# A change to a kernel

A Trainium2 kernel in Tile. Each change is traced through the code before it is run; then its result is given, and at the end why.

## The inputs

From the reference program:

~~~python
D_MODEL = 1024
BATCH = 1
SEQ = 1024
DEPTH = 1
A_HEADS = 8
A_HEAD_DIM = 64
A_WIDTH = A_HEADS * A_HEAD_DIM
IDX_HEADS = 8
IDX_DIM = 32
INDEX_TOPK = 256
SPARSE_Q_BLOCK = 64
N_BUCKETS = 32
MAX_DISTANCE = 128
B_HEADS = 4
B_KEY_DIM = 64
B_VAL_DIM = 128
B_KEY_WIDTH = B_HEADS * B_KEY_DIM
B_WIDTH = B_HEADS * B_VAL_DIM
GATE_RANK = 16
GATE_TEMP = 16.0
GLA_CHUNK = 64
MIX_WIDTH = A_WIDTH + B_WIDTH
PROJ_SPLITS = (A_WIDTH, A_WIDTH, A_WIDTH,
               IDX_HEADS * IDX_DIM, IDX_DIM, IDX_HEADS,
               B_KEY_WIDTH, B_KEY_WIDTH, B_WIDTH,
               GATE_RANK, B_WIDTH)
PROJ_WIDTH = 3 * A_WIDTH + IDX_HEADS * IDX_DIM + IDX_DIM + IDX_HEADS + 2 * B_KEY_WIDTH + B_WIDTH + GATE_RANK + B_WIDTH
N_GROUPS = 4
EXPERTS_PER_GROUP = 8
N_EXPERTS = N_GROUPS * EXPERTS_PER_GROUP
EXPERT_TOPK = 2
D_EXPERT = 256
EPS = 1e-6
kernel_name = "hymba_dsa_gla_hier_moe_layer"
_drawn_inputs = setup_inputs
def setup_inputs(seed: int = 0) -> dict:
    key = jax.random.key(seed)
    ks = jax.random.split(key, 20)
    f32 = jnp.float32
    nrm = lambda k, shape, scale: jax.random.normal(k, shape, f32) * scale
    return {
        "x": nrm(ks[0], (BATCH, SEQ, D_MODEL), 1.0),
        "norm1_g": 1.0 + nrm(ks[1], (DEPTH, D_MODEL), 0.01),
        "w_in": nrm(ks[2], (DEPTH, D_MODEL, PROJ_WIDTH), D_MODEL ** -0.5),
        "q_norm_g": 1.0 + nrm(ks[3], (DEPTH, A_HEAD_DIM), 0.01),
        "k_norm_g": 1.0 + nrm(ks[4], (DEPTH, A_HEAD_DIM), 0.01),
        "rel_bias": nrm(ks[5], (N_BUCKETS, A_HEADS), 0.5),
        "gla_gate_w2": nrm(ks[6], (DEPTH, GATE_RANK, B_KEY_WIDTH), GATE_RANK ** -0.5),
        "gla_gate_b": nrm(ks[7], (DEPTH, B_KEY_WIDTH), 0.1),
        "gla_out_norm_g": 1.0 + nrm(ks[8], (DEPTH, B_VAL_DIM), 0.01),
        "w_out": nrm(ks[9], (DEPTH, MIX_WIDTH, D_MODEL), MIX_WIDTH ** -0.5),
        "norm2_g": 1.0 + nrm(ks[10], (DEPTH, D_MODEL), 0.01),
        "w_router_group": nrm(ks[11], (DEPTH, D_MODEL, N_GROUPS), D_MODEL ** -0.5),
        "b_router_group": nrm(ks[12], (DEPTH, N_GROUPS), 0.01),
        "w_router_expert": nrm(ks[13], (DEPTH, D_MODEL, N_EXPERTS), D_MODEL ** -0.5),
        "b_router_expert": nrm(ks[14], (DEPTH, N_EXPERTS), 0.01),
        "w_exp_gate": nrm(ks[15], (DEPTH, N_EXPERTS, D_MODEL, D_EXPERT), D_MODEL ** -0.5),
        "w_exp_up": nrm(ks[16], (DEPTH, N_EXPERTS, D_MODEL, D_EXPERT), D_MODEL ** -0.5),
        "w_exp_down": nrm(ks[17], (DEPTH, N_EXPERTS, D_EXPERT, D_MODEL), D_EXPERT ** -0.5),
    }
def setup_inputs(seed=0):
    import zlib
    import numpy as np
    out = dict(_drawn_inputs(seed))
    spreads = {}
    factors = {'norm1_g': 2.768,
     'q_norm_g': 8.0,
     'k_norm_g': 8.0,
     'gla_out_norm_g': 4.208,
     'norm2_g': 3.089,
     'b_router_group': 4.868,
     'b_router_expert': 4.497}
    for name, (base, spread) in spreads.items():
        noise = np.random.default_rng([zlib.crc32(name.encode()), seed]).standard_normal(out[name].shape)
        drawn = base * np.exp(spread * noise) if base else spread * noise
        out[name] = __import__('jax').numpy.asarray(drawn.astype(out[name].dtype))
    for name, factor in factors.items():
        out[name] = (out[name] * factor).astype(out[name].dtype)
    return out
~~~

## The kernel

This version passes the check below. Parts that the changes do not touch are left out, as marked.

~~~python
from contextlib import ExitStack
from itertools import chain
from statistics import NormalDist
import numpy as np
import concourse.bass as bass
import concourse.tile as tile
from concourse import mybir
from concourse._compat import with_exitstack
F32 = mybir.dt.float32
F32R = mybir.dt.float32r
F16 = mybir.dt.float16
BF = mybir.dt.bfloat16
I32 = mybir.dt.int32
U8 = mybir.dt.uint8
AF = mybir.ActivationFunctionType
OP = mybir.AluOpType
AX = mybir.AxisListType
PSUM = bass.MemoryType.PSUM
DRAM = bass.MemoryType.DRAM
P = 128
S = 1024
D = 1024
NT = S // P
KC = D // P
EPS = 1e-6
QA, KA, VA, IQ, GLR, QB, KB, VB, RG = 0, 512, 1024, 1536, 2856, 1832, 2088, 2344, 2872
TOPK = 256
TARGET = 252.0
NSEARCH = 7
NEG = -1e30
MARK = -3e38
OUTSIDE = -2e38
MARK_T = -2.5e38
CAP = 96
NE = 32
WBUFS = 9
XBUFS = 2
MT = 1
H2 = 2
STEPS = (4, 9, 24, 45, 46)
SPLIT0 = "GVGGGGGG"
AHEAD = (1, 5)
SLT = 3
DEEP = 2
RING = (4, 8)
YBUFS = 1
FIRST = 1
LASTK = 4
LASTD = 512
SPLIT1 = "VVVVVVGV"
AFTER = (4, 5, 6, 7)
OPER = 22
OPO = 1
SLOPE = ((), (1.0, 0.0), (1.0, 0.0), (1.0, 0.0))
ROOM = (2.2, 2.8, 3.3, 3.3)
OROOM = (0, 0, 0, 6000, 6000, 6000, 6000, 6000, 0)
H2T = 1
GBUFS = 9
LOG_FLOOR = -21.0 * 16.0
LEVELS = (64, 32, 16, 8)
BUCKET_START = [0, 1, 2, 3, 4, 5, 6, 7, 8, 9, 10, 11, 12, 13, 14, 15, 16, 19, 21, 24, 27, 31, 35, 40, 46, 52, 59,
                67, 77, 87, 99, 113]
CF_ZQ = 0
CF_CS = CF_ZQ + 6
CF_TOK = CF_CS + 6
CF_IOTA8 = CF_TOK + NT
CF_FILL = CF_IOTA8 + 8
CF_STEP = CF_FILL + NT
CF_IDENT = CF_STEP + 4
CF_EPS = CF_IDENT + P
CF_N = CF_EPS + 2
CH_TRI = 0
CH_ONE = P
CH_IOTA = 2 * P
CH_N = CH_IOTA + NE
def constants():
    cf = np.zeros((P, CF_N), np.float32)
    dist = np.maximum(255 - np.arange(384), 0)
    bucket = np.searchsorted(np.array(BUCKET_START), dist, side="right") - 1
    cb = np.zeros((P, 384), np.float32)
    cb[bucket, np.arange(384)] = 1.0
    cb[31] -= 1.0
    nd = NormalDist()
    for j in range(6):
        for p in range(P):
            n = (j + 2) * P + p + 1
            z = nd.inv_cdf(1.0 - TARGET / (n + 0.5))
            cf[p, CF_ZQ + j] = z
            cf[p, CF_CS + j] = 1.0 / (n * nd.pdf(z))
    ar = np.arange(P)
    cf[:, CF_TOK:CF_TOK + NT] = ar[:, None] + P * np.arange(NT)[None]
    cf[:, CF_IOTA8:CF_IOTA8 + 8] = np.arange(8)[None]
    cf[:, CF_FILL:CF_FILL + NT] = CAP - 1 - ar[:, None] - P * np.arange(NT)[None]
    cf[:, CF_STEP:CF_STEP + 4] = 32.0 * np.arange(4)[None]
    cf[:, CF_IDENT:CF_IDENT + P] = np.eye(P)
    cf[:, CF_EPS:CF_EPS + 2] = EPS, 64 * EPS
    ch = np.zeros((P, CH_N), np.float32)
    ch[:, CH_TRI:CH_TRI + P] = ar[:, None] < ar[None]
    ch[:, CH_ONE:CH_ONE + P] = 1.0
    ch[:, CH_IOTA:CH_IOTA + NE] = np.arange(NE)[None]
    cm = np.zeros((P, 5, P), np.float32)
    s, t = ar[:, None], ar[None]
    for i, h in enumerate(LEVELS):
        cm[:, i] = (s // (2 * h) == t // (2 * h)) & (s % (2 * h) < h) & (t % (2 * h) >= h)
    cm[:, 4] = (s // 8 == t // 8) & (s <= t)
    return np.concatenate([cf, ch, cm.reshape(P, 5 * P), cb], axis=1)
@with_exitstack
def layer(ctx, tc, x, norm1_g, w_in, q_norm_g, k_norm_g, rel_bias, gla_gate_w2, gla_gate_b, gla_out_norm_g, w_out,
          norm2_g, w_router_group, b_router_group, w_router_expert, b_router_expert, w_exp_gate, w_exp_up,
          w_exp_down, con, out, dbg={}):
    nc = tc.nc
    V, A, G, T = nc.vector, nc.scalar, nc.gpsimd, nc.tensor
    def dump(name, ap):
        if name in dbg:
            nc.sync.dma_start(dbg[name], ap)
    def f32(ap):
        return ap.bitcast(F32)
    A.preload_act_table_set("natural_log_exp_and_others")
    const = ctx.enter_context(tc.tile_pool(name="const", bufs=1, side="left"))
    p_psum = ExitStack()
    psum = p_psum.enter_context(tc.tile_pool(name="psum", bufs=2, space=PSUM))
    n_mm, n_tp = 3, 2
    dram = ctx.enter_context(tc.tile_pool(name="dram", bufs=1, space=DRAM))
    def ps_pj():
        return psum.tile([P, 512], F32, tag="pj", name="pj", bufs=2)
    def ps_tp():
        return psum.tile([P, 4, P], F32, tag="tp", name="tp", bufs=n_tp)
    def ps_mm():
        return psum.tile([P, 512], F32, tag="mm", name="mm", bufs=n_mm)
    def ps_po():
        return psum.tile([P, 512], F32, tag="po", name="po", bufs=1)
    def rsqrt(pool, y, ss, scale, bias, n, eng=None):
        e = eng or V
        u = pool.tile([P, n], F32, name="rs_u", tag=f"rs_u{n}")
        w = pool.tile([P, n], F32, name="rs_w", tag=f"rs_w{n}")
        A.activation(w, ss, AF.Ln, scale=scale, bias=eps[bias])
        A.activation(w, w, AF.Exp, scale=-0.5)
        e.tensor_scalar(u, ss, -0.5 * scale, -0.5 * bias, op0=OP.mult, op1=OP.add)
        if n == 1 and not eng:
            V.scalar_tensor_tensor(u, w, u, w, op0=OP.mult, op1=OP.mult)
        else:
            e.tensor_tensor(u, u, w, op=OP.mult)
            e.tensor_tensor(u, u, w, op=OP.mult)
        if eng:
            e.tensor_scalar(u, u, 1.5, None, op0=OP.add)
            e.tensor_tensor(y, w, u, op=OP.mult)
        else:
            V.scalar_tensor_tensor(y, u, 1.5, w, op0=OP.add, op1=OP.mult)
    cf = const.tile([P, CF_N], F32, name="cf")
    nc.sync.dma_start(cf, con[:, :CF_N])
    ident = cf[:, CF_IDENT:CF_IDENT + P]
    eps = {EPS: cf[:, CF_EPS:CF_EPS + 1], 64 * EPS: cf[:, CF_EPS + 1:CF_EPS + 2]}
    ch = const.tile([P, CH_N], F16, name="ch")
    g1 = const.tile([P, KC], F32, name="g1")
    gvo = const.tile([P, 1], F32, name="gvo")
    gb = const.tile([P, 2], F32, name="gb")
    rb = const.tile([32, 8], F32, name="rb")
    gqk = const.tile([P, 1], F32, name="gqk")
    gk_ = const.tile([P, 1], F32, name="gk_")
    rstd = const.tile([P, NT], F32, name="rstd")
    nrstd = const.tile([P, NT], F32, name="nrstd")
    ssq = const.tile([P, NT], F32, name="ssq")
    small = const
    h2d = dram.tile([S, D + NE], F32, name="h2d")
    skew = dram.tile([8, P, 384], F32, name="skew")
    mixd = [dram.tile([P, KC, P], F32, name=f"mixd{t}") for t in range(NT)]
    rtp = ctx.enter_context(tc.tile_pool(name="rtp", bufs=1, side="left"))
    sel = rtp.tile([P, NT, NE], F16, name="sel")
    gates_k = rtp.tile([P, NT, NE], F32, name="gates_k")
    p_mask = ExitStack()
    mkp = p_mask.enter_context(tc.tile_pool(name="mkp", bufs=1, side="left"))
    gm = mkp.tile([P, 5, P], U8, name="gm")
    w2 = mkp.tile([16, 256], F32, name="w2")
    glr = mkp.tile([P, NT, 16], F32, name="glr")
    maskb = mkp.tile([P, NT * (NT + 1) // 2 * P], BF, name="maskb")
    def mask(t, a=0, b=None):
        o = t * (t + 1) // 2 * P
        return maskb[:, o + a:o + ((t + 1) * P if b is None else b)]
    p_h = ExitStack()
    hp = p_h.enter_context(tc.tile_pool(name="hp", bufs=NT, side="right"))
    wp = p_h.enter_context(tc.tile_pool(name="wp", bufs=WBUFS, side="right"))
    hT = []
    p2 = ExitStack()
    gqp = p2.enter_context(tc.tile_pool(name="gqp", bufs=10, side="right"))
    p1 = ExitStack()
    scp = p1.enter_context(tc.tile_pool(name="scp", bufs=1, side="left"))
    acc = {t: scp.tile([P, (t + 1) * P], F32, name=f"acc{t}") for t in range(2, NT)}
    p1b = ExitStack()
    idp = p1b.enter_context(tc.tile_pool(name="idp", bufs=2, side="left"))
    p1c = ExitStack()
    w1p = p1c.enter_context(tc.tile_pool(name="w1p", bufs=1, side="right"))
    def load_w(pieces, pool=None, width=384):
        wh, wl = [], []
        for kk in range(0, KC, 2):
            raw = wp.tile([P, 2, 384], F32, tag="wr", name="wr", bufs=3)[:, :, :width]
            o = 0
            for c, n in pieces:
                nc.sync.dma_start(raw[:, :, o:o + n],
                                  w_in[0, kk * P:(kk + 2) * P, c:c + n].rearrange("(k p) c -> p k c", p=P))
                o += n
            for k in range(2):
                a = (pool or wp).tile([P, width], F32R, tag=f"wh{kk + k}" if pool else "wh", name="wh")
                b = (pool or wp).tile([P, width], F32R, tag=f"wl{kk + k}" if pool else "wl", name="wl")
                A.activation(a, raw[:, k], AF.Copy)
                (V if pool else G).tensor_tensor(b, raw[:, k], f32(a), op=OP.subtract)
                wh.append(a)
                wl.append(b)
        return wh, wl
    def project_steps(t, w, done, width=384):
        wh, wl = w
        ps = ps_pj()
        for k in range(KC):
            hh, hl = hT[t][:, 0, k], hT[t][:, 1, k]
            for i, (x_, y_) in enumerate(((hh, wh), (hh, wl), (hl, wh))):
                T.matmul(ps[:, :width], x_, y_[k], start=(k == 0 and i == 0), stop=(k == KC - 1 and i == 2))
                if k == KC - 1 and i == 2:
                    done(ps)
                yield width * 0.43
    def project(t, w, width=384):
        out_ = []
        for _ in project_steps(t, w, out_.append, width):
            pass
        return out_[0]
    def prepare(t):
        xt = idp.tile([P, D], F32, name="xt", tag="big", bufs=3)
        nc.sync.dma_start(xt, x[0, t * P:(t + 1) * P])
        hT.append(hp.tile([P, 2, KC, P], F32R, name="hT", tag="hT"))
        sq = idp.tile([P, D], BF, name="sq", tag="sq", bufs=1)
        for hf in range(2):
            tp = ps_tp()
            for k in range(4):
                T.transpose(tp[:, k], xt[:, (hf * 4 + k) * P:(hf * 4 + k + 1) * P], ident)
            hi, lo = (hT[t][:, i, hf * 4:hf * 4 + 4] for i in range(2))
            xs = idp.tile([P, 4, P], F32, name="xs", tag="xs")
            V.tensor_tensor(xs, tp, g1[:, hf * 4:hf * 4 + 4, None].to_broadcast([P, 4, P]), op=OP.mult)
            A.activation(hi, xs, AF.Copy)
            V.tensor_tensor(lo, xs, f32(hi), op=OP.subtract)
        c = slice(t, t + 1)
# ... lines 239 to 254 left out
    k4T = idp.tile([P, S], F32R, name="k4T", bufs=1)
    iww = idp.tile([P, NT, 8], F32, name="iww", bufs=1)
    q4Ts = {}
    prs = {}
    def index_evac(t, pj):
        pr = prs[t] = idp.tile([P, 312], F32, name="pr", tag="pr")
        A.activation(pr, pj[:, :312], AF.Copy, scale=rstd[:, t:t + 1])
        V.tensor_scalar(iww[:, t], pr[:, 288:296], 0.0625, None, op0=OP.mult)
    def index_operands(t):
        pr = prs[t]
        k4 = idp.tile([P, 2, 2, 32], F32R, name="k4", tag="k4")
# ... lines 266 to 274 left out
        q4 = idp.tile([P, 8, 2, 2, 32], F32R, name="q4", tag="q4", bufs=1)
# ... lines 276 to 280 left out
        q4T = idp.tile([P, 8, P], F32R, name="q4T", tag="q4T", bufs=3)
# ... lines 282 to 288 left out
    def score_steps(t):
        q4T = q4Ts[t]
        L = (t + 1) * P
        for h in range(8):
            rl = idp.tile([P, S], F32, name="rl", tag="big", bufs=3)
# ... lines 294 to 307 left out
    def qkv_load(p):
        c = p * P
        return load_w([(QB + c, P), (KB + c, P), (VB + 2 * c, P)])
    def vr_load(p):
        c = p * P
        return load_w([(VB + 2 * c + P, P), (RG + 2 * c, 2 * P)])
    def evac_qkv(p, t, pj):
        gq[p, t] = gqp.tile([P, 384], F32, name="gq", tag="gq", bufs=GBUFS)
        A.activation(gq[p, t], pj[:, :384], AF.Copy, scale=rstd[:, t:t + 1])
    def evac_vr(p, t, pj):
        g = pools["gvp"].tile([P, 384], F32, name="gv", tag="gv", bufs=GBUFS)
        gv[p, t] = g
        A.activation(g[:, :P], pj[:, :P], AF.Copy, scale=rstd[:, t:t + 1])
        e = g[:, P:]
        A.activation(e, pj[:, P:384], AF.Exp, scale=nrstd[:, t:t + 1])
        A.activation(e, e, AF.Ln, bias=1.0)
        A.activation(e, e, AF.Exp, scale=-1.0)
        V.scalar_tensor_tensor(e, pj[:, P:384], rstd[:, t:t + 1], e, op0=OP.mult, op1=OP.mult)
    def project_qkv(p, t, w):
        evac_qkv(p, t, project(t, w))
    def project_vr(p, t, w):
        evac_vr(p, t, project(t, w))
    for t in range(2, NT):
        prepare(t)
    craw = idp.tile([P, CH_N + 5 * P], F32, name="craw", tag="big", bufs=3)
# ... lines 333 to 335 left out
    def filler():
# ... lines 337 to 343 left out
        pools["gvp"] = p2.enter_context(tc.tile_pool(name="gvp", bufs=1, side="right"))
# ... lines 345 to 360 left out
    with tc.manual_schedule(engines={mybir.EngineType.PE}):
        fill = filler()
        complete = 3
        for t in range(2, NT):
            while complete < t:
                complete = max(complete, next(fill)[1])
            for room in score_steps(t):
                while room > 0:
                    ns, c = next(fill)
                    room -= ns
                    complete = max(complete, c)
        for _ in fill:
            pass
    gvp = pools["gvp"]
    bsk = wp.tile([P, 2, 384], F32, tag="wr", name="bsk", bufs=3)
# ... lines 376 to 383 left out
    glp = p2.enter_context(tc.tile_pool(name="glp", bufs=1, side="right"))
    srp = p1.enter_context(tc.tile_pool(name="srp", bufs=2, side="left"))
    st = {n: srp.tile([P, 6], F32, name="st_" + n, bufs=1) for n in
          "s1 s2 mean sd v c lo hi clo chi num den w tmp".split()}
    gei = srp.tile([P, 6], I32, name="gei", bufs=1)
    lti = srp.tile([P, 6], I32, name="lti", bufs=1)
    for t in range(2, NT):
        j = t - 2
        m = t * P
        jk = srp.tile([P, S], F32, name="jk", tag="jk")
        A.activation(jk[:, :m], acc[t][:, :m], AF.Copy, accum_out=st["s1"][:, j:j + 1])
        jk = srp.tile([P, S], F32, name="jk", tag="jk")
# ... lines 396 to 410 left out
    def search(it):
        for t in range(2, NT):
            j = t - 2
            jk = srp.tile([P, S], F32, name="jk", tag="jk")
# ... lines 415 to 439 left out
    nbad = const.tile([P, 1], F32, name="nbad")
    def search_end():
# ... lines 442 to 448 left out
        zero = srp.tile([P, P], F32, name="zero", tag="zero", bufs=1)
# ... lines 450 to 456 left out
    def make_mask(t):
        j = t - 2
        L = (t + 1) * P
        m8 = srp.tile([P, 8], F32, name="m8", tag="m8")
        k8 = srp.tile([P, 8], F32, name="k8", tag="k8")
        kp = srp.tile([P, 8], I32, name="kp", tag="kp")
        b1 = srp.tile([P, S], F32, name="b1", tag="jk")
# ... lines 464 to 469 left out
        b2 = srp.tile([P, S], F32, name="b2", tag="jk")
        V.match_replace(b2[:, :L], k8, b1[:, :L], MARK)
        V.tensor_scalar(mask(t), b2[:, :L], MARK_T, -NEG, op0=OP.is_gt, op1=OP.mult)
    st_s = [glp.tile([P, P], F32, name=f"st_s{p}") for p in range(2)]
    at = [glp.tile([P, 2, 2, P], F32, name=f"at{i}") for i in range(1)]
    for a in at:
        G.memset(a, 0.0)
    def halves(ap, h):
        v = ap.rearrange("p a t -> p (a t)").rearrange("p (n s) -> p n s", s=2 * h)
        return v[:, :, :h], v[:, :, h:]
    def by_head():
        return [ps_mm()[:, :2 * P].rearrange("p (i t) -> p i t", i=2) for _ in range(2)]
    stage, gla_out = {}, {}
    def run(g):
        for _ in g:
            pass
    def weave(main, fill):
        room = 0
        for ns in main:
            room += ns
            while room > 0:
                ns = next(fill, None)
                if ns is None:
                    room = 0
                    break
                room -= ns
    def gla1(p, u):
        ts = (2 * u, 2 * u + 1)
# ... lines 498 to 501 left out
        qk = glp.tile([P, 4, P], F32, name="qk", tag="qk", bufs=2)
# ... lines 503 to 507 left out
        glT = glp.tile([16, 2, P], F32, name="glT", tag="glT")
# ... lines 509 to 512 left out
        zb = glp.tile([P, 2, P], F32, name="zb", tag="zb")
        l = glp.tile([P, 2, P], F32, name="l", tag="l")
# ... lines 515 to 521 left out
        b = glp.tile([P, 2, P], F32, name="b", tag="b")
        bc = glp.tile([P, 2, P], F32, name="bc", tag="bc")
# ... lines 524 to 526 left out
        dd = glp.tile([P, 6, 2, P], F32, name="dd", tag="dd", bufs=2)
# ... lines 528 to 537 left out
        en = glp.tile([P, 2, P], F32, name="en", tag="en", bufs=2)
        A.activation(en, dd[:, 5], AF.Exp, scale=-0.0625)
        A.activation(dd, dd, AF.Exp, scale=0.0625)
        eb = glp.tile([P, 2, P], F32, name="eb", tag="eb", bufs=2)
        A.activation(eb, b, AF.Exp, scale=0.0625)
        el = glp.tile([P, 2], F32, name="el", tag="el", bufs=2)
# ... lines 544 to 555 left out
    def gla2(p, u):
# ... lines 557 to 575 left out
        kt = glp.tile([P, 2, P], F32, name="kt", tag="kt")
        A.activation(kt, tk[:, 0:2], AF.Copy)
        yield 400
        po = by_head()
# ... lines 580 to 595 left out
        ms = glp.tile([P, 4], F32, name="ms", tag="ms")
        sq = glp.tile([P, P], F32, name="gsq", tag="gsq")
# ... lines 598 to 601 left out
        o = glp.tile([P, 4, P], F32, name="o", tag="qk", bufs=2).rearrange("p (i h) d -> p i h d", i=2)
# ... lines 603 to 606 left out
        def finish():
            tp = ps_tp()
            for i in range(2):
                for h in range(2):
                    T.transpose(tp[:, 2 * i + h], o[:, i, h], ident)
            oT = glp.tile([P, 4, P], F32, name="oT", tag="qk", bufs=2)
            A.activation(oT, tp, AF.Copy, scale=gvo)
            for i, t in enumerate(ts):
                nc.sync.dma_start(mixd[t][:, 4 + 2 * p:6 + 2 * p], oT[:, 2 * i:2 * i + 2])
        gla_out[p] = finish
    run(gla1(0, 0))
    search(0)
    search(1)
    w = qkv_load(1)
    run(gla1(0, 1))
    for u in range(4):
        run(gla2(0, u))
        project_qkv(1, 2 * u, w)
        project_qkv(1, 2 * u + 1, w)
        if u < 2:
            search(2 * u + 2)
            search(2 * u + 3)
            run(gla1(0, u + 2))
        elif u == 2:
            search(6)
            search_end()
            run(gla1(1, 0))
    gla_out.pop(0)()
    run(gla1(1, 1))
    make_mask(2)
    make_mask(3)
    make_mask(4)
    w = vr_load(1)
    for t in range(4):
        project_vr(1, t, w)
    for t in range(5, NT):
        make_mask(t)
    nb16 = const.tile([P, 1], F16, name="nb16")
    V.tensor_copy(nb16, nbad)
    pf = ps_pj()
    T.matmul(pf[0:1, 0:1], nb16, ch[:, CH_ONE:CH_ONE + 1], start=True, stop=True)
    flag = const.tile([1, 1], I32, name="flag")
    V.tensor_copy(flag, pf[0:1, 0:1])
    rv = nc.vector.value_load(flag[0:1, 0:1], min_val=0, max_val=6 * P)
    with tc.If(rv > 0):
        for t in range(2, NT):
            m8 = srp.tile([P, 8], F32, name="fm8", tag="m8")
            for i in range(TOPK // 8):
                V.max(m8, acc[t])
                V.match_replace(acc[t], m8, acc[t], MARK)
            V.tensor_scalar(mask(t), acc[t], MARK_T, -NEG, op0=OP.is_gt, op1=OP.mult)
    p1.close()
    p_att = ExitStack()
    ap1 = p_att.enter_context(tc.tile_pool(name="ap1", bufs=1, side="left"))
    kT = [ap1.tile([P, 2, S], F32R, name="kT0", tag="kT0"), None]
    va = [ap1.tile([P, NT, P], F32, name="va0", tag="va0"), None]
    bts = {}
    def load_bias(p, pool):
        bts[p] = pool.tile([P, 2, 256], F32, name="bt", tag="bt")
        for i in range(2):
            src = bass.AP(tensor=skew.tensor, offset=skew.offset + (2 * p + i) * P * 384 + 127,
                          ap=[[383, P], [1, 256]])
            nc.sync.dma_start(bts[p][:, i], src)
    def a_load(p):
        return load_w([(QA + p * P, P), (KA + p * P, P), (VA + p * P, P)])
    qparts, qk2s = {}, {}
    def attention_norm(p, t, pj):
        qk = ap1.tile([P, 4, 64], F32, name="aqk", tag="aqk")
        A.activation(qk.rearrange("p h d -> p (h d)"), pj[:, :256], AF.Copy, scale=rstd[:, t:t + 1])
        A.activation(va[p % 2][:, t], pj[:, 256:384], AF.Copy, scale=rstd[:, t:t + 1])
        sq = ap1.tile([P, 4, 64], F32, name="asq", tag="asq")
        A.activation(sq, qk, AF.Square)
        sm = ap1.tile([P, 4], F32, name="asm", tag="asm")
        V.tensor_reduce(sm, sq, axis=AX.X, op=OP.add)
        rsqrt(ap1, sm, sm, 1.0 / 64, EPS, 4)
        qk2 = qk2s[p, t] = ap1.tile([P, 4, 2, 64], F32, name="qk2", tag="qk2")
        V.tensor_tensor(qk2, qk[:, :, None, :].to_broadcast([P, 4, 2, 64]),
                        sm[:, :, None, None].to_broadcast([P, 4, 2, 64]), op=OP.mult)
    def attention_operands(p, t):
        qk2 = qk2s.pop((p, t))
        tp = ps_po().rearrange("p (a t) -> p a t", a=4) if OPO else ps_tp()
        for h in range(4):
            T.transpose(tp[:, h], qk2[:, h].rearrange("p a d -> p (a d)"), ident)
        qp = ap1.tile([P, 2, 2, P], F32R, name="qp", tag="qp", bufs=8)
        qparts[p, t] = qp
        A.activation(qp[:, 0], tp[:, 0:2], AF.Copy, scale=gqk)
        V.scalar_tensor_tensor(qp[:, 1], tp[:, 0:2], gqk, f32(qp[:, 0]), op0=OP.mult, op1=OP.subtract)
        dst = kT[p % 2][:, :, t * P:(t + 1) * P]
        A.activation(dst, tp[:, 2:4], AF.Copy)
        V.tensor_tensor(dst[64:128], tp[64:128, 2:4], f32(dst[64:128]), op=OP.subtract)
    def attention_projections(p):
        w = a_load(p)
        for t in range(NT):
            for n, ns in enumerate(project_steps(t, w, lambda ps: attention_norm(p, t, ps))):
                yield ns
                if qk2s and n == OPER:
                    attention_operands(*list(qk2s)[0])
                    yield 440
    def gla_fill(w):
        for t in range(4, NT):
            yield from project_steps(t, w, lambda ps: evac_vr(1, t, ps))
        load_bias(0, ap1)
        yield from attention_projections(0)
    def gla_main():
        for u in range(4):
            for ns in gla2(1, u):
                yield ns * ROOM[u]
            if u < 2:
                yield from gla1(1, u + 2)
    manual = ExitStack()
    manual.enter_context(tc.manual_schedule(engines={mybir.EngineType.PE}))
    fill = gla_fill(w)
    weave(gla_main(), fill)
    run(fill)
    gla_out.pop(1)()
    p2.close()
    ap2 = p_att.enter_context(tc.tile_pool(name="ap2", bufs=1, side="left"))
    kT[1] = ap2.tile([P, 2, S], F32R, name="kT1")
    va[1] = ap2.tile([P, NT, P], F32, name="va1")
    atp = p_att.enter_context(tc.tile_pool(name="atp", bufs=2, side="left"))
    def scores(p, t, i):
        L = (t + 1) * P
        near = min(L, 256)
        far = L - near
        qp = qparts[p, t]
        cb = atp.tile([P, 256], F32, name="cb", tag="cb")
        G.tensor_tensor(cb[:, :near], bts[p][:, i, 256 - near:], mask(t, far, L), op=OP.add)
        z = atp.tile([P, S], F32, name="z", tag="z", bufs=3)
        mx = atp.tile([P, 4], F32, name="mx", tag="mx", bufs=4)
        mn, j = 3e38, 0
        for c, n in key_chunks(t):
            ps = ps_mm()
            T.matmul(ps[:, :n], qp[:, 0, i], kT[p % 2][:, i, c:c + n], start=True, stop=False)
            T.matmul(ps[:, :n], qp[:, 1, i], kT[p % 2][:, i, c:c + n], start=False, stop=True)
            for a, b, add in ((c, min(c + n, far), mask(t)), (max(c, far), c + n, None)):
                if a < b:
                    add_ = mask(t, a, b) if add is not None else cb[:, a - far:b - far]
                    V.tensor_tensor_reduce(z[:, a:b], ps[:, a - c:b - c], add_, 1.0, mn, OP.add, OP.min,
                                           mx[:, j:j + 1])
                    mn, j = mx[:, j:j + 1], j + 1
        A.activation(z[:, :L], z[:, :L], AF.Exp, bias=mn, scale=-1.0, accum_out=mx[:, 3:4])
        V.reciprocal(mx[:, 3:4], mx[:, 3:4])
        V.tensor_scalar(z[:, :L], z[:, :L], mx[:, 3:4], None, op0=OP.mult)
        return z
    def transpose_probs(t, z):
        pt = atp.tile([P, NT, P], F32, name="pt", tag="pt", bufs=3)
        for kb in range(0, t + 1, 4):
            n = min(4, t + 1 - kb)
            tp = ps_tp()
            for j in range(n):
                T.transpose(tp[:, j], z[:, (kb + j) * P:(kb + j + 1) * P], ident)
            if kb == 0:
                A.activation(pt[:, kb:kb + n], tp[:, :n], AF.Copy)
            else:
                V.tensor_copy(pt[:, kb:kb + n], tp[:, :n])
        return pt
    def values(p, t, pts):
        po = ps_po()
        for kb in range(t + 1):
            for i in range(2):
                T.matmul(po[64 * i:64 * i + 64, :P], va[p % 2][:, kb, i * 64:i * 64 + 64], pts[i][:, kb],
                         start=(kb == 0), stop=(kb == t))
        oa = atp.tile([P, P], F32, name="oa", tag="oa")
        A.activation(oa, po[:, :P], AF.Copy)
        nc.sync.dma_start(mixd[t][:, p], oa)
    def attend(sequence, before=None):
        for now in sequence + [None]:
            zs, pts = [], []
            for i in range(2):
                if now:
                    zs.append(scores(*now, i))
                    yield
                if before:
                    pts.append(transpose_probs(before[1], before[2][i]))
                    yield
            if before:
                values(*before[:2], pts)
                yield
            before = now and (*now, zs)
    def attention_main():
        tail = None
        steps = attend([(p, t) for p in range(3) for t in range(NT)] + [(3, t) for t in reversed(range(NT))])
        return steps
    main = attention_main()
    slot = [2] + [5] * 31 + [3]
    for p in range(1, 4):
        fill = attention_projections(p)
        load_bias(p, atp)
        for t in range(NT):
            n = slot[(p - 1) * NT + t]
            room = 0
            for _ in range(n):
                next(main)
                room += (24 * 384 * 0.43 + 440) / n * (SLOPE[p][0] - SLOPE[p][1] * t)
                while room > 0:
                    ns = next(fill, None)
                    if ns is None:
                        break
                    room -= ns
        run(fill)
    attention_operands(3, NT - 1)
    p_h.close()
    p_mx = ExitStack()
    mxp = p_mx.enter_context(tc.tile_pool(name="mxp", bufs=2, side="right"))
    woh, wol, p6s = {}, {}, []
    for c in (1, 0):
        p6s.append(ExitStack())
        wop = p6s[-1].enter_context(tc.tile_pool(name=f"wop{c}", bufs=1, side="right"))
        for k in range(KC):
            woh[k, c] = wop.tile([P, 512], F32R, name=f"woh{k}_{c}")
            wol[k, c] = wop.tile([P, 512], F32R, name=f"wol{k}_{c}")
    g2b = mxp.tile([P, D], F32, name="g2b", bufs=1)
    g2 = mxp.tile([P, KC], F32, name="g2", bufs=1)
    wr = mxp.tile([P, KC, 36], F32, name="wr", bufs=1)
    rbias = mxp.tile([P, 36], F32, name="rbias", bufs=1)
    for k in range(KC):
        wraw = mxp.tile([P, D], F32, name="wraw", tag="xt2", bufs=XBUFS)
        nc.sync.dma_start(wraw, w_out[0, k * P:(k + 1) * P])
        for c in range(2):
            half = wraw[:, c * 512:c * 512 + 512]
            A.activation(woh[k, c], half, AF.Copy)
            (G if k % 3 == 2 else V).tensor_tensor(wol[k, c], half, f32(woh[k, c]), op=OP.subtract)
    nc.sync.dma_start(g2b, norm2_g.to_broadcast([P, D]))
    with nc.allow_non_contiguous_dma("small parameter"):
        nc.sync.dma_start(g2, norm2_g[0].rearrange("(k p) -> p k", p=P))
        nc.sync.dma_start(wr[:, :, 0:4], w_router_group[0].rearrange("(k p) g -> p k g", p=P))
        nc.sync.dma_start(wr[:, :, 4:36], w_router_expert[0].rearrange("(k p) g -> p k g", p=P))
    nc.sync.dma_start(rbias[:, 0:4], b_router_group.to_broadcast([P, 4]))
    nc.sync.dma_start(rbias[:, 4:36], b_router_expert.to_broadcast([P, NE]))
    V.tensor_tensor(wr, wr, g2[:, :, None].to_broadcast([P, KC, 36]), op=OP.mult)
    tri, one = ch[:, CH_TRI:CH_TRI + P], ch[:, CH_ONE:CH_ONE + P]
    lacc = rtp.tile([P, 8, 4, 2, 3], F32, name="lacc")
    count = rtp.tile([P, NE], F16, name="count")
    pos = rtp.tile([P, NT, NE], F32, name="pos")
    ne = rtp.tile([P, NE], F32, name="ne")
    mine = rtp.tile([P, NE], I32, name="mine")
    idx = rtp.tile([P, NE], I32, name="idx")
    def positions(j, t):
        pl = ps_mm()
        T.matmul(pl[:, 64:64 + NE], tri, sel[:, t], start=True, stop=(j == 0))
        if j:
            T.matmul(pl[:, 64:64 + NE], one, count, start=False, stop=True)
        return pl
    def list_slots(j, t, pl, free):
        slot = mxp.tile([P, NE], F32, name="slot", tag="slot", bufs=1)
        V.scalar_tensor_tensor(slot, free, cf[:, CF_FILL + j:CF_FILL + j + 1], pl[:, 64:64 + NE], op0=OP.mult,
                               op1=OP.add)
        ge = mxp.tile([P, 4, NE], F16, name="lge", tag="lge", bufs=1)
        V.tensor_tensor(ge, slot[:, None, :].to_broadcast([P, 4, NE]),
                        cf[:, CF_STEP:CF_STEP + 4, None].to_broadcast([P, 4, NE]), op=OP.is_ge)
        low = mxp.tile([P, NE], F16, name="low", tag="low", bufs=1)
        V.scalar_tensor_tensor(slot, ge[:, 1], -32.0, slot, op0=OP.mult, op1=OP.add)
        V.scalar_tensor_tensor(slot, ge[:, 2], -32.0, slot, op0=OP.mult, op1=OP.add)
        V.tensor_scalar(low, slot, 1000.0, None, op0=OP.min)
        return ge, low
    def list_places(low):
        bb = mxp.tile([P, NE, 32], F16, name="bb", tag="bb", bufs=1)
        V.tensor_tensor(bb, low[:, :, None].to_broadcast([P, NE, 32]),
                        ch[:, None, CH_IOTA:CH_IOTA + 32].to_broadcast([P, NE, 32]), op=OP.is_equal)
        return bb
    def list_products(pl, bb, aa):
        plv = pl[:, 128:320].rearrange("p (b i s g) -> p b i s g", b=8, i=4, s=2)
        for b in range(8):
            T.matmul(plv[:, b], bb[:, 4 * b:4 * b + 4].rearrange("p e l -> p (e l)"),
                     aa[:, :, :, 4 * b:4 * b + 4].rearrange("p s g i -> p i s g"), start=True, stop=True)
        return plv
    def extend_count(j, t):
        if j:
            V.tensor_tensor(count, count, sel[:, t], op=OP.add)
        else:
            V.tensor_copy(count, sel[:, t])
    def extend_lists(j, t):
        pl = positions(j, t)
        extend_count(j, t)
        free = mxp.tile([P, NE], F32, name="free", tag="free", bufs=1)
        V.tensor_scalar(free, sel[:, t], -1.0, 1.0, op0=OP.mult, op1=OP.add)
        ge, low = list_slots(j, t, pl, free)
        V.tensor_copy(pos[:, t], pl[:, 64:64 + NE])
        bb = list_places(low)
        V.tensor_scalar(ge, ge, cf[:, CF_TOK + t:CF_TOK + t + 1], None, op0=OP.mult)
        aa = mxp.tile([P, 2, 3, NE], F16, name="aa", tag="aa", bufs=1)
        V.tensor_tensor(aa[:, 1], ge[:, 0:3], ge[:, 1:4], op=OP.subtract)
        V.tensor_tensor(aa[:, 0], aa[:, 1], sel[:, t, None, :].to_broadcast([P, 3, NE]), op=OP.mult)
        V.tensor_tensor(aa[:, 1], aa[:, 1], aa[:, 0], op=OP.subtract)
        yield
        plv = list_products(pl, bb, aa)
        if j:
            V.tensor_tensor(lacc, lacc, plv, op=OP.add)
        else:
            V.tensor_copy(lacc, plv)
    xts, mixed, halves = {}, {}, 0
    def project_out(t):
        xt = xts[t] = mxp.tile([P, D], F32, name="xt2", tag="xt2", bufs=XBUFS)
        nc.sync.dma_start(xt, x[0, t * P:(t + 1) * P])
        mt = mxp.tile([P, KC, P], F32, name="mt", tag="mt", bufs=MT)
        mixed[t] = nc.sync.dma_start(mt, mixd[t])
        mhl = []
        for hf in range(2):
            m = mxp.tile([P, 2, 4, P], F32R, name="mhl", tag="mhl", bufs=2)
            A.activation(m[:, 0], mt[:, 4 * hf:4 * hf + 4], AF.Copy)
            (G if hf else V).tensor_tensor(m[:, 1], mt[:, 4 * hf:4 * hf + 4], f32(m[:, 0]), op=OP.subtract)
            mhl.append(m)
        for c in range(2):
            ps = ps_pj()
            cols = xt[:, c * 512:c * 512 + 512]
            for k in range(KC):
                m = mhl[k // 4]
                for i, (lhs, w) in enumerate(((m[:, 0], woh), (m[:, 0], wol), (m[:, 1], woh))):
                    T.matmul(ps, lhs[:, k % 4], w[k, c], start=(k == 0 and i == 0),
                             stop=(k == KC - 1 and i == 2))
                    if i == 2 and k == KC - 1:
                        nonlocal halves
                        halves += 1
                        n = 256 if c and t == order[-1] else 512
                        for a in range(0, 512, n):
                            V.tensor_tensor(cols[:, a:a + n], ps[:, a:a + n], cols[:, a:a + n], op=OP.add)
                        if c:
                            nc.sync.dma_start(out[0, t * P:(t + 1) * P], xt)
                    yield
    def transposed(x2, h2T, c, n):
        tp = ps_tp()
        for k in range(n):
            T.transpose(tp[:, k], x2[:, (c + k) * P:(c + k + 1) * P], ident)
        A.activation(h2T[:, c:c + n], tp[:, :n], AF.Copy)
    def router(pr, h2T, ks):
        for k in ks:
            T.matmul(pr[:, :36], h2T[:, k], wr[:, k], start=(k == 0), stop=(k == KC - 1))
    def route_tiles():
        h2T = mxp.tile([P, KC, P], F32, name="h2T", tag="h2T", bufs=H2T)
        h2 = mxp.tile([P, D + NE], F32, name="h2", tag="h2", bufs=H2)
        sm = mxp.tile([P, 16], F32, name="sm", tag="sm")
        lg = mxp.tile([P, 40], F32, name="lg", tag="lg")
        G.memset(lg[:, 4:8], OUTSIDE)
        return h2T, h2, sm, lg
    def select(t, pr, sm, lg):
        V.scalar_tensor_tensor(lg[:, 0:4], pr[:, 0:4], sm[:, 0:1], rbias[:, 0:4], op0=OP.mult, op1=OP.add)
        V.scalar_tensor_tensor(lg[:, 8:40], pr[:, 4:36], sm[:, 0:1], rbias[:, 4:36], op0=OP.mult, op1=OP.add)
        m8 = mxp.tile([P, 8], F32, name="gm8", tag="gm8")
        V.max(m8, lg[:, 0:8])
        V.memset(m8[:, 1:8], -MARK)
        mr = mxp.tile([P, 8], F32, name="mr", tag="mr")
        V.match_replace(mr, m8, lg[:, 0:8], MARK)
        V.tensor_scalar(mr, mr, MARK_T, NEG, op0=OP.is_gt, op1=OP.mult)
        em = mxp.tile([P, 4, 8], F32, name="em", tag="em")
        V.tensor_tensor(em, lg[:, 8:40].rearrange("p (g e) -> p g e", g=4), mr[:, 0:4, None].to_broadcast([P, 4, 8]),
                        op=OP.add)
        emf = em.rearrange("p g e -> p (g e)")
        k8 = mxp.tile([P, 8], F32, name="gk8", tag="gk8")
        V.max(k8, emf)
        V.memset(k8[:, 2:8], -MARK)
        mr2 = mxp.tile([P, NE], F32, name="mr2", tag="mr2")
        V.match_replace(mr2, k8, emf, MARK)
        V.tensor_scalar(sel[:, t], mr2, MARK_T, None, op0=OP.is_lt)
        return m8, k8, emf
    def exponentials(m8, k8, emf, lg, sm):
        V.tensor_scalar(sm[:, 3:4], k8[:, 0:1], -1.0, None, op0=OP.mult)
        V.tensor_scalar(sm[:, 1:2], m8[:, 0:1], -1.0, None, op0=OP.mult)
        eg = mxp.tile([P, 4], F32, name="eg", tag="eg")
        ex = mxp.tile([P, NE], F32, name="ex", tag="ex")
        A.activation(ex, emf, AF.Exp, bias=sm[:, 3:4])
        A.activation(eg[:, 0:2], k8[:, 0:2], AF.Exp, bias=sm[:, 3:4], accum_out=sm[:, 4:5])
        A.activation(eg, lg[:, 0:4], AF.Exp, bias=sm[:, 1:2], accum_out=sm[:, 2:3])
        return ex
    def route(t):
        x2 = xts[t]
        h2T, h2, sm, lg = route_tiles()
        for hf in range(2):
            half = slice(512 * hf, 512 * hf + 512)
            transposed(x2, h2T, 4 * hf, 4)
            A.activation(h2[:, half], x2[:, half], AF.Square, accum_out=sm[:, 6 + hf:7 + hf])
            yield
        V.tensor_tensor(sm[:, 0:1], sm[:, 6:7], sm[:, 7:8], op=OP.add)
        pr = ps_mm()
        router(pr, h2T, range(KC))
        rsqrt(mxp, sm[:, 0:1], sm[:, 0:1], 1.0 / D, EPS, 1)
        m8, k8, emf = select(t, pr, sm, lg)
        V.scalar_tensor_tensor(h2[:, :D], x2, sm[:, 0:1], g2b, op0=OP.mult, op1=OP.mult)
        ex = exponentials(m8, k8, emf, lg, sm)
# ... lines 985 to 989 left out
    def finish_route(j, t):
# ... lines 991 to 1003 left out
        junk = mxp.tile([P, D], F32, name="junk", tag="xt2", bufs=XBUFS)
# ... lines 1005 to 1007 left out
        w = mxp.tile([P, 1], F32, name="rs_wl", tag="rs_wl", bufs=1)
        u = mxp.tile([P, 1], F32, name="rs_ul", tag="rs_ul", bufs=1)
# ... lines 1010 to 1020 left out
        free = mxp.tile([P, NE], F32, name="free", tag="free", bufs=1)
        V.tensor_scalar(free, sel[:, t], -1.0, 1.0, op0=OP.mult, op1=OP.add)
        by = mxp.tile([P, 2, NE], F16, name="by", tag="by", bufs=1)
# ... lines 1024 to 1030 left out
        aa = mxp.tile([P, 2, 3, NE], F16, name="aa", tag="aa", bufs=1)
        gd = mxp.tile([P, 3, NE], F16, name="gd", tag="gd", bufs=1)
# ... lines 1033 to 1059 left out
    def load(dst, src, deep=DEEP):
        ins = nc.sync.dma_start(dst, src)
        if len(loads) >= deep:
            tc.add_manual_dep(ins.ins, loads[-deep].ins.name, mybir.DependencyInfo(
                mybir.DependencyClass.Sync, mybir.DependencyReason.DATA), reason="in flight")
        loads.append(ins)
    def load_up(e):
        wgu = ewps[e % 5 == 4].tile([P, KC, 2, 256], F32, name="wgu", tag="wgu")
        n = KC if e < NE - 1 else LASTK
        for k in range(0, KC, n):
            for i, w in enumerate((w_exp_gate, w_exp_up)):
                load(wgu[:, k:k + n, i], w[0, e, k * P:(k + n) * P].rearrange("(k p) f -> p k f", p=P),
                     DEEP * KC // n if k else DEEP)
        return wgu
    def load_down(e):
        wd = ewps[2 * (e % 5 == 4)].tile([P, 2, D], F32, name="wd", tag="wd")
        n = D if e < NE - 1 else LASTD
        for c in range(0, D, n):
            load(wd[:, :, c:c + n], w_exp_down[0, e, :, c:c + n].rearrange("(c p) d -> p c d", p=P),
                 DEEP if e < NE - 1 else DEEP * KC // LASTK)
        return wd
    raws = {}
    def routed():
        for j, t in enumerate(order[:-1]):
            yield from route(t)
            yield
            yield from extend_lists(j, t)
            yield
        yield from finish_route(NT - 1, order[-1])
# ... lines 1089 to 1091 left out
    def finish():
        for j, t in enumerate(order):
            for n, _ in enumerate(project_out(t)):
                yield 216
                if n in STEPS and (j or n == STEPS[-1]):
                    next(side)
                    yield 500
    fill = finish()
    for j in range(NT + 1):
        room = 0
        n = slot[3 * NT + j]
        for _ in range(n):
            if next(main, 1) is None:
                room += OROOM[j] / n
            while room > 0:
                room -= next(fill)
    p_att.close()
    p_mask.close()
    ewps.append(p7.enter_context(tc.tile_pool(name="ewp", bufs=4, side="left")))
    def split_up(wgu, parts, engines):
        for k in range(KC):
            split(wgu[:, k].rearrange("p a f -> p (a f)"), parts, engines[k])
            yield
    def split_down(wd, parts, engines):
        for i in range(4):
            split(wd[:, i // 2, i % 2 * 512:i % 2 * 512 + 512], parts, engines[i])
            yield
    def split(u, parts, engine):
        nonlocal split_count
        pool = spls[split_count % sum(RING) >= RING[0]]
        split_count += 1
        hi = pool.tile([P, 512], F32R, name="ehi", tag="ehi")
        lo = pool.tile([P, 512], F32R, name="elo", tag="elo")
        A.activation(hi, u, AF.Copy)
        (G if engine == "G" else V).tensor_tensor(lo, u, f32(hi), op=OP.subtract)
        parts.append((hi, lo))
    spls, parts0, split_count = [], [], 0
    for _ in fill:
# ... lines 1130 to 1133 left out
        if halves == 2 * NT - 1 and not spls:
            p6s.pop().close()
            ewps.append(p7.enter_context(tc.tile_pool(name="ewx", bufs=1, side="left")))
            raws[4] = [load_up(4)]
            spls.append(p7.enter_context(tc.tile_pool(name="ring0", bufs=RING[0], side="left")))
# ... lines 1139 to 1142 left out
    spls.append(p7.enter_context(tc.tile_pool(name="ring1", bufs=RING[1], side="left")))
# ... lines 1144 to 1151 left out
    psum = p_psum.enter_context(tc.tile_pool(name="psum3", bufs=2, space=PSUM))
    n_mm, n_tp = 4, 2
    over = rtp.tile([1, 1], F32, name="over")
    V.tensor_reduce(over, ne[0:1], axis=AX.X, op=OP.max)
    overi = rtp.tile([1, 1], I32, name="overi")
# ... lines 1157 to 1159 left out
    ewps.append(p8.enter_context(tc.tile_pool(name="ewy", bufs=1, side="right")))
    exp_ = p8.enter_context(tc.tile_pool(name="exp", bufs=2, side="right"))
    def three(ps, x, y, first, last):
        T.matmul(ps, x[0], y[0], start=first, stop=False)
        T.matmul(ps, x[0], y[1], start=False, stop=False)
        T.matmul(ps, x[1], y[0], start=False, stop=last)
    def split_tokens(x, n):
        x["xT"] = exp_.tile([P, 2, KC, n], F32R, name="xT", tag="xT")
        for hf in range(2):
# ... lines 1169 to 1174 left out
            if hf and "e" in x:
                x["gate"] = exp_.tile([P, 1], F32, name="gate", tag="gate", bufs=3)[:n]
                G.tensor_copy(x["gate"], x["xg"][:n, D + x["e"]:D + x["e"] + 1])
            yield
    def up(x, n):
        pu = ps_pj()
        for k in range(KC):
            three(pu[:n], (x["xT"][:, 0, k], x["xT"][:, 1, k]), x["parts"][k], k == 0, k == KC - 1)
            if k == KC - 1:
                sl = x["sl"] = exp_.tile([P, 256], F32, name="sl", tag="sl")
                A.activation(sl[:n], pu[:n, 0:256], AF.Silu)
                V.scalar_tensor_tensor(sl[:n], sl[:n], x["gate"], pu[:n, 256:512], op0=OP.mult, op1=OP.mult)
            yield
    def down(x, n, store):
# ... lines 1189 to 1191 left out
        hTt = exp_.tile([P, 2, 2, n], F32R, name="hTt", tag="hTt")
# ... lines 1193 to 1195 left out
        y = exp_.tile([P, D], F32, name="y", tag="y", bufs=YBUFS)
# ... lines 1197 to 1205 left out
    def fetch(e):
        xg = exp_.tile([P, D + NE], F32, name="xg", tag="xg", bufs=3)
        ins = G.indirect_dma_start(out=xg[:CAP], out_offset=None, in_=h2d[:],
                                   in_offset=bass.IndirectOffsetOnAxis(ap=idx[:CAP, e:e + 1], axis=0))
        return {"xg": xg, "e": e, "ins": ins}
    def store_to(e):
        def store(y):
            G.indirect_dma_start(out=out[0], out_offset=bass.IndirectOffsetOnAxis(ap=idx[:CAP, e:e + 1], axis=0),
                                 in_=y[:CAP], in_offset=None, compute_op=OP.add)
        return store
# ... lines 1216 to 1270 left out
    exp_ = p7.enter_context(tc.tile_pool(name="exp_all", bufs=2, side="right"))
    nov = nc.values_load(overi[0:1, 0:1], min_val=0, max_val=S)
    god = dram.tile([NE, P, NT], F32, name="god")
    with tc.If(nov > CAP):
        gov = exp_.tile([P, NE, NT], F32, name="gov", bufs=1)
# ... lines 1276 to 1279 left out
        with tc.For_i(0, NE, 1) as e:
            wgu = ewps[0].tile([P, KC, 2, 256], F32, name="wgu", tag="wgu")
            nc.sync.dma_start(wgu[:, :, 0], w_exp_gate[0, bass.ds(e, 1)].rearrange("o (k p) f -> p (o k) f", p=P))
            nc.sync.dma_start(wgu[:, :, 1], w_exp_up[0, bass.ds(e, 1)].rearrange("o (k p) f -> p (o k) f", p=P))
            wd = ewps[0].tile([P, 2, D], F32, name="wd", tag="wd")
# ... lines 1285 to 1288 left out
            ge = exp_.tile([P, NT], F32, name="ge", tag="ge")
            nc.sync.dma_start(ge, god[bass.ds(e, 1)].rearrange("o p t -> p (o t)"))
            for t in range(NT):
                x["xg"] = exp_.tile([P, D + NE], F32, name="xg", tag="xg", bufs=3)
                nc.sync.dma_start(x["xg"][:, :D], h2d[t * P:(t + 1) * P, :D])
                def store(y, t=t):
                    G.dma_start(out[0, t * P:(t + 1) * P], y, accum_op=OP.add)
# ... lines 1296 to 1301 left out
def key_chunks(t):
    L = (t + 1) * P
    if L <= 512:
        return [(0, L)]
    first = 384 if L in (640, 896) else 512
    return [(0, first), (first, L - first)]
_INS = ['x', 'norm1_g', 'w_in', 'q_norm_g', 'k_norm_g', 'rel_bias', 'gla_gate_w2', 'gla_gate_b', 'gla_out_norm_g',
        'w_out', 'norm2_g', 'w_router_group', 'b_router_group', 'w_router_expert', 'b_router_expert', 'w_exp_gate',
        'w_exp_up', 'w_exp_down']
def kernel(**inputs):
# ... lines 1312 to 1316 left out
    for name, a in named:
        arrays[f"in_{name}_dram"] = a
        args.append(nc.dram_tensor(f"in_{name}_dram", a.shape, mybir.dt.from_np(a.dtype), kind="ExternalInput").ap())
    args.append(nc.dram_tensor("out_0_dram", (1, S, D), F32, kind="ExternalOutput").ap())
# ... lines 1321 to 1325 left out
~~~

## The check

Each version is built for the chip and then run in the instruction-level simulator with its race detector on. The run must end, and the outputs must be finite and agree with the reference within bounds. A version can fail by a data race, a semaphore race, a deadlock, NaN or inf, wrong values, a read of memory that it has not written, or a refusal by the build. The simulator fills memory that was never written with NaN and refuses most reads of bytes that still belong to an earlier tile. Tile gives a tile its slot at its first write; tiles of one tag take their slots in the order in which the code first writes them, while other ready work may be reordered; a deadlock over slots is found when the kernel is built.

## Change 1, to the kernel above

~~~diff
--- before.py
+++ after.py
@@ -50,8 +50,8 @@
 SPLIT1 = "VVVVVVGV"
 AFTER = (4, 5, 6, 7)
 OPER = 22
-OPO = 1
-SLOPE = ((), (1.0, 0.0), (1.0, 0.0), (1.0, 0.0))
+OPO = 0
+SHARE = (None,) + ((.95,1.55,1.3,1.2,1.1,.8,.6,.5),) * 3
 ROOM = (2.2, 2.8, 3.3, 3.3)
 OROOM = (0, 0, 0, 6000, 6000, 6000, 6000, 6000, 0)
 H2T = 1
@@ -797,7 +797,7 @@
             room = 0
             for _ in range(n):
                 next(main)
-                room += (24 * 384 * 0.43 + 440) / n * (SLOPE[p][0] - SLOPE[p][1] * t)
+                room += (24 * 384 * 0.43 + 440) / n * SHARE[p][t]
                 while room > 0:
                     ns = next(fill, None)
                     if ns is None:
~~~

### Trace

1. Hunks in order.
 - `OPO = 0`: in `attention_operands`, `tp` comes from `ps_tp()` (tag `tp`, 2 banks) instead of `ps_po()` (tag `po`, 1 bank).
 - `SLOPE` goes and `SHARE` arrives: `(None,)` plus three copies of an 8-tuple.
 - The room line uses `SHARE[p][t]`, which moves projection matmuls and `attention_operands` calls relative to `main` in PE order. Tags affected by the order: `qp` (8 slots), `qk2`, `kT`, `va`, `tp`, `pj`.

2. Names and indices. `SHARE` has length 4 and is read for p = 1..3 and t = 0..7, each tuple holding 8 numbers. The only printed use of `SLOPE` is the replaced one. Indexing is sound.

3. Shape of the new PSUM tile. `ps_tp()` is `[P, 4, P]` F32, 2 KiB, one bank. The old path rearranged `[P, 512]` to the same 4 by 128. `tp[:, h]`, `tp[:, 0:2]` and `tp[64:128, 2:4]` fit it. The pool stays 2 + 2 + 3 + 1 = 8 banks. ACT and VectorE read it, both of which may read PSUM.

4. Pace. One projected tile is 24 yields of 165.12 plus one 440: U = 4402.88. Cumulative share: .95, 2.5, 3.8, 5.0, 6.1, 6.9, 7.5, 8.0. A yield may overshoot by under 0.1 U, and `room = 0` drops that debt at each t. `attention_operands(p, t)` runs at `n == OPER` (22) of tile t+1, near progress t + 1.86.

5. Does a scores call ever meet a missing `qparts[p, t]`? `(0,7)` remains in `qk2s` after the GLA phase and is issued in p=1, t=0: 23 x 165.12 = 3797.8, below the room of 4182.7. `scores(0,7)` comes in slot 7. `run(fill)` completes all other tiles of p before `scores(p, ·)`, and `(p,7)` is issued in the first slot of the next p. `(3,7)` is the explicit call after the loop, before the reversed p=3 items. No KeyError.

6. Could `qp` reuse put a PE cycle in place? `qp` for `(p,t)` takes the slot of `(p-1,t)`, so the matmuls of `scores(p-1,t)` must precede anything PE that waits on its evacuation.
 - t=0: progress 1.86 falls in slot 1; scores are in slot 0.
 - t=3: slot 3 runs 4.04, 4.28, 4.52, 4.76, 5.0; 4.86 is reached at step 5, both scores are issued by step 3.
 - t=4: 5.22, 5.44, 5.66, 5.88; reached about step 4, and even with accumulated overshoot not before step 3's `next(main)`, which precedes the fill.
 - t=5: 6.86 against 6.74, 6.9: the last step.
 - t=6: 7.86, slot 7.
 Every needed read is earlier on PE.

7. Operand buffers `kT` and `va`. `kT[p % 2]` for p=2 is first written by `attention_operands(2,0)` in slot 9; `scores(0,7)` was slot 7. `va[0]` is written by `attention_norm(2,0)`, at the 24th matmul. In slot 8 the room is 4182.7; 3797.8 is spent, then the 440 yield makes 4237.8 and the loop stops, so the norm falls in slot 9. `values(0,7)` is the fifth step of slot 8. The p=3 pass repeats this with `va[1]` and slot 16. Tile tracks these write-after-read edges, and they point backwards on PE.

8. Can two `tp` banks lock? In the attention phase each `transpose_probs` bank is evacuated into `pt`; 3 slots serve two live tiles, the old pair being read by an earlier `values`. The operand bank is evacuated into `qp` and `kT`, whose waits are on earlier PE work (steps 6, 7). So a stalled third allocation always gets a release.

9. The GLA phase also interleaves `tp` now. `gla2` shows `tk` evacuated by `A.activation(kt, tk[:, 0:2], AF.Copy)` before a yield; most of its other lines are left out, as are most of those of `gla1`. Operand evacuation there needs only fresh `qp` slots, `kT[0]` and `gqk`, none dependent on later PE work, so its bank is returned whatever `gla2` holds. `po` becomes used by `values` alone in the printed lines.

10. Single-buffer `qk2`: the norm of tile t+1 (n=23) follows the operand transposes of tile t (n=22), unchanged by pacing. The `pj` evacuation likewise needs nothing later.

11. Bank collisions: the Trainium skill states two engines on one bank and quadrant collide, and the tracked dependencies keep each transposes-then-evacuate pair ordered; the tiles are separate banks.

12. Weighing: arithmetic and operands are identical, only placement and order change. The riskiest access is `qp` reuse at t=3..5, closed by the scores issued at steps 1 and 3 of the same slot. The forecast is a pass, with the unseen `gla2` lines as the remaining doubt.

Verdict before the run: it passes the check (chance of passing: 92 in 100).

### Result

The version passed the check.

## Why change 1 passed

A near version deadlocked:

~~~text
DeadlockException: Deadlock detected!
Tile wh_5613 (needed by I-5615, InstActivation from kernel.py::204) is waiting for a slot of tag 'wh' (without tag= or offset=, a tile's tag is its name) of pool 'wp' (bufs=9); all of that tag's slots are held by wh_4732, wh_4736, wh_4744, wh_4748, wh_4756, wh_4760, wh_4768, wh_4772, wh_5609.
Tile wr_5641 (needed by I-5642, InstDMACopy from kernel.py::198) is waiting for a slot of tag 'wr' (without tag= or offset=, a tile's tag is its name) of pool 'wp' (bufs=3); all of that tag's slots are held by wr_5605, wr_5617, wr_5629.
[cut]
~~~

From that version to this one:

~~~diff
--- before.py
+++ after.py
@@ -51,6 +51,6 @@
 AFTER = (4, 5, 6, 7)
 OPER = 22
-OPO = 1
-SLOPE = ((), (1.8, 0.2), (1.8, 0.2), (1.8, 0.2))
+OPO = 0
+SHARE = (None,) + ((.95,1.55,1.3,1.2,1.1,.8,.6,.5),) * 3
 ROOM = (2.2, 2.8, 3.3, 3.3)
 OROOM = (0, 0, 0, 6000, 6000, 6000, 6000, 6000, 0)
@@ -798,5 +798,5 @@
             for _ in range(n):
                 next(main)
-                room += (24 * 384 * 0.43 + 440) / n * (SLOPE[p][0] - SLOPE[p][1] * t)
+                room += (24 * 384 * 0.43 + 440) / n * SHARE[p][t]
                 while room > 0:
                     ns = next(fill, None)
~~~

The rule comes from the code, since the printed message names only `wh` and `wr`: `qp` has `bufs=8`, so `(p,t)` takes the slot of `(p-1,t)` and is evacuated only after both scores of `(p-1,t)`. On PE those must precede anything needing the operand's bank back.

In the near version, slot 4 spends 4402.88 over 5 steps. Dropped overshoots leave tile 6 with 2 yields done; 21 more cost 3467.52, under the 3522.30 granted by step 4. So `attention_operands(p, 5)` is issued at step 4, into `po` (one bank). Step 5 is `values(p-1, 3)`, which needs `po`; its release needs `scores(p-1, 5)`, in slot 5. PE waits on itself. The weights of that pass stay held, likely the eight older `wh` tiles in the message; `wh_5613` and `wr_5641` are victims. The message does not print the `po`/`qp` pair.

In this version the same 5 comes after 3137.28 of slot 5, past step 4's 2817.84, so at step 5, after `scores(p-1, 5)`. `OPO = 0` also takes operands off `po`. Either edit alone was not run.

On a chip. No chip run of this version is shown, and a pass in the simulator leaves that open.

The trace in hindsight. The forecast was right. Step 6 decided it. With dropped overshoots recounted, `(p,3)`, `(p,4)` and `(p,5)` fall at steps 5, 4 and 5 of slots 3, 4 and 5, each after the two scores at steps 1 and 3. It leaves out t=1, 2 and 7, which also hold: slot 2 step 2, slot 3 step 1, and the first slot of the next pass or the explicit last call. Step 9 notes `po` is left to `values`, without the cycle that removes. Step 9 rested partly on left-out `gla1` and `gla2` lines; the pass settles that doubt for the simulator.

To carry over. When a change repaces hand-ordered PE work, run the budget step by step with its dropped overshoots. Check that each operand's slot is freed by scores issued before any PE work that needs the operand's PSUM bank back.
